# A change to a kernel

A Trainium2 kernel in raw Bass. Each change is traced through the code before it is run; then its result is given, and at the end why.

## The inputs

From the reference program:

~~~python
D_MODEL = 1024
BATCH = 1
SEQ = 256
DEPTH = 1
CHUNK = 64
N_ATTN_HEADS = 8
HEAD_DIM = 64
D_ATTN = N_ATTN_HEADS * HEAD_DIM
D_LRU = D_MODEL - D_ATTN
N_LRU_BLOCKS = 8
LRU_BLOCK = D_LRU // N_LRU_BLOCKS
CONV_WIDTH = 4
LRU_C = 8.0
N_IDX_HEADS = 8
IDX_DIM = 64
TOPK_MAX = 256
Q_BLOCK = 128
NUM_BUCKETS = 32
MAX_DISTANCE = 128
D_FF = 2816
N_MOD = 9
EPS = 1e-6
SPLIT_SIZES = (D_ATTN, D_ATTN, D_ATTN, N_IDX_HEADS * IDX_DIM, IDX_DIM, N_IDX_HEADS, D_LRU, D_LRU)
D_IN = sum(SPLIT_SIZES)
DEPTH_2 = 2
GRID_W = 64
CTX_LEN = 256
N_MIXERS = 3
ROPE_THETA = 10000.0
NEG_INF = -1e30
MLA_V = 64
MLA_HEADS = D_MODEL // MLA_V
MLA_NOPE = 64
MLA_ROPE = 32
MLA_QK = MLA_NOPE + MLA_ROPE
MLA_Q_LORA = 12 * MLA_V
MLA_KV_LORA = 4 * MLA_V
DIFF_HD = 64
DIFF_HEADS = D_MODEL // (2 * DIFF_HD)
DIFF_WIDTH = DIFF_HEADS * 2 * DIFF_HD
SWA_HD = 64
SWA_HEADS = D_MODEL // SWA_HD
SWA_KV_HEADS = 4
SWA_GROUP = SWA_HEADS // SWA_KV_HEADS
WINDOW = 128
PEER_HEADS = 8
PEER_KEYS = 128
def setup_inputs(seed=0):
    out = dict(first_inputs(seed))
    for name, value in second_inputs(seed + 1).items():
        if name != "x":
            out[name + "_2"] = value
    return out
def setup_inputs(seed=0):
    import zlib
    import numpy as np
    out = dict(_drawn_inputs(seed))
    spreads = {}
    factors = {'lru_conv_b': 3.784,
     'lru_b_a': 8.0,
     'lru_b_i': 8.0,
     'ffn2_post_g': 3.282,
     'norm_mix_2': 8.0,
     'norm_ffn_2': 4.815,
     'mla_g_cq_2': 8.0,
     'mla_g_ckv_2': 8.0,
     'mla_g_q_2': 8.0,
     'mla_g_k_2': 8.0,
     'diff_g_q_2': 8.0,
     'diff_g_k_2': 8.0,
     'diff_g_sub_2': 8.0}
    for name, (base, spread) in spreads.items():
        noise = np.random.default_rng([zlib.crc32(name.encode()), seed]).standard_normal(out[name].shape)
        drawn = base * np.exp(spread * noise) if base else spread * noise
        out[name] = jnp.asarray(drawn.astype(out[name].dtype))
    for name, factor in factors.items():
        out[name] = (out[name] * factor).astype(out[name].dtype)
    return out
~~~

## The kernel

This version passes the check below. Parts that the changes do not touch are left out, as marked.

~~~python
from contextlib import ExitStack
import itertools
import numpy as np
import concourse.bass as bass
from concourse import mybir
F32 = mybir.dt.float32
F32R = mybir.dt.float32r
U32 = mybir.dt.uint32
I32 = mybir.dt.int32
ALU = mybir.AluOpType
ACT = mybir.ActivationFunctionType
AX = mybir.AxisListType
P = 128
D = 1024
DT = D // P
SEQ = 256
# ... lines 17 to 31 left out
PEER_TOPK = 16
# ... lines 33 to 37 left out
RING = 4
# ... lines 39 to 42 left out
GATE_ROWS = (4, 4)
# ... lines 44 to 77 left out
    at, out = 0, {}
# ... lines 79 to 86 left out
        self.sem, self.base = sem, base
    def at(self, n):
        return n + self.base
# ... lines 90 to 96 left out
class Core:
# ... lines 98 to 100 left out
        self.xT = sb("xT", [P, DT, BOTH])
        self.hT = sb("hT", [P, DT, BOTH])
        self.ring = sb("ring", [P, RING, TILES * P])
# ... lines 104 to 111 left out
        self.rows = sb("rows", [P, N_ROWS])
# ... lines 113 to 141 left out
        self.chunk_products = self.sem("chunk_products")
# ... lines 143 to 153 left out
    def enter(self, eng, stage):
        if stage:
            eng.wait_ge(self.stage_done, stage)
    def col(self, name, i=0, n=None):
        at, width = COL_AT[name]
        n = width - i if n is None else n
        return self.cols[:, at + i:at + i + n]
    def row(self, name):
        at, width = ROW_AT[name]
# ... lines 163 to 165 left out
    def room(self, at, *shape, arena=None):
        n = int(np.prod(shape))
        assert at + n <= (2 * HALF_LEN if arena is self.half else ARENA), (at, shape)
        flat = (self.arena if arena is None else arena)[:, at:at + n]
        if len(shape) == 1:
            return flat
        names = "abcde"[:len(shape)]
        return flat.rearrange(f"p ({' '.join(names)}) -> p {' '.join(names)}",
                              **{c: s for c, s in zip(names[1:], shape[1:])})
# ... lines 175 to 178 left out
def each_chunk(eng, n, body, peel=RING):
# ... lines 180 to 191 left out
def first(f, n):
    return isinstance(f, int) and f < n
def one(i):
    return bass.ds(i, 1) if not isinstance(i, int) else slice(i, i + 1)
# ... lines 196 to 198 left out
    def __init__(self, k, g, n, at, bufs=2):
        self.k, self.g, self.n, self.bufs = k, g, n, bufs
# ... lines 201 to 277 left out
        self.load = k.count_of("small_loads", 16)
# ... lines 279 to 286 left out
        act.dma_start(k.rows[:], io["rows"]).then_inc(self.load.sem, 16)
        act.dma_start(k.xT[:, :, 0:SEQ], io["xT"]).then_inc(self.x_load.sem, 16)
# ... lines 289 to 317 left out
        self.row = k.room(0, 2, 512)
# ... lines 319 to 380 left out
class SideModulation:
# ... lines 382 to 400 left out
        for g, group in enumerate(self.groups):
# ... lines 402 to 416 left out
    def load(self, pool, g):
# ... lines 418 to 453 left out
        for b, which in blocks:
# ... lines 455 to 468 left out
class SideTurn:
    def __init__(self, side, g, ms, bank, blocks=(), layer=None, column=0):
        self.side, self.g, self.bank, self.blocks, self.layer = side, g, bank, blocks, layer
        self.column = column
        self.which = [i for i, (_, m, _, _) in enumerate(side.totals[g]) if m in ms]
# ... lines 474 to 477 left out
        side, k = self.side, self.side.k
# ... lines 479 to 486 left out
    def vector(self, dve):
        side, k = self.side, self.side.k
        dve.wait_ge(self.turned.sem, self.turned.at(1))
        for n, i in enumerate(self.which):
# ... lines 491 to 497 left out
            last = dve.tensor_tensor(out, turned, bias, ALU.add)
# ... lines 499 to 503 left out
def mean_root(k, act, sums_ready, T, width, root_ready, region=None):
# ... lines 505 to 507 left out
class Norm(Stage):
# ... lines 509 to 513 left out
        self.k, self.s, self.parts, self.high, self.before, self.after = k, k.stage(), parts, high, before, after
# ... lines 515 to 527 left out
    def scalar(self, act):
# ... lines 529 to 540 left out
        for t in range(DT):
            for lo, hi, _, shift in self.parts:
# ... lines 543 to 545 left out
                last = act.activation(out[:, t, lo:hi], k.hT[:, t, lo:hi], ACT.Identity, bias=shift[:, t:t + 1])
# ... lines 547 to 562 left out
        T = self.hi - self.lo
# ... lines 564 to 594 left out
    def __init__(self, k, gain, at, before, after=None):
        self.k, self.s, self.gain, self.before, self.after = k, k.stage(), gain, before, after
# ... lines 597 to 652 left out
        self.k, self.s, self.h, self.side, self.group = k, k.stage(), h, side, group
        self.w = SplitWeights(k, FIRST[name + "_up"], FT + FT // 2, 0)
        self.act = k.split_room(8192 + 2048, 2, FT, SEQ)
        at = 10240 + 2 * FT * SEQ
# ... lines 657 to 659 left out
        self.hidden = k.count_of("ffn_hidden", FT)
# ... lines 661 to 852 left out
class Recurrence:
    def __init__(self, k):
        self.k = k
        m, at = k.mix, 23040
# ... lines 857 to 861 left out
        self.gates = k.count_of("lru_gates", 1)
        self.steps = k.count_of("lru_steps", 10)
        self.acts = k.count_of("lru_acts", 10)
        self.sums = k.count_of("lru_sums", 1)
        self.sp = k.small[:, 16:64].rearrange("p (a b) -> p a b", b=4)
    def begin(self, dve):
        sp, lam = self.sp, self.k.col("lam")
# ... lines 869 to 892 left out
        sp, chain = self.sp, self.chain
# ... lines 894 to 916 left out
    def sigmoids(self, act, g):
# ... lines 918 to 921 left out
        for c in range(4):
            last = act.activation(out[:, c, :], k.ps[:, 4 + 2 * g + c // 2, (c % 2) * SEQ:(c % 2 + 1) * SEQ], ACT.Sigmoid,
# ... lines 924 to 928 left out
    def scale_gates(self, dve):
        t, sp = self.t, self.sp
        dve.wait_ge(self.acts.sem, self.acts.at(2))
        for c in range(4):
            last = dve.tensor_scalar(t["r"][:, c, :], t["r"][:, c, :], sp[:, 9, c:c + 1], None, ALU.mult)
        last.then_inc(self.steps.sem, 1)
        self.chain(dve.tensor_tensor(t["i"], t["i"], t["xc"], ALU.mult))
    def decays(self, act):
# ... lines 937 to 939 left out
        act.activation(t["a"], t["r"], ACT.Exp).then_inc(self.acts.sem, 1)
    def vector(self, dve, step):
        t, chain = self.t, self.chain
        if step == 0:
            dve.wait_ge(self.acts.sem, self.acts.at(4))
# ... lines 945 to 947 left out
        elif step == 6:
            dve.wait_ge(self.acts.sem, self.acts.at(5))
# ... lines 950 to 957 left out
    def scalar(self, act, u):
        t = self.t
        if u == 6:
            act.wait_ge(self.steps.sem, self.steps.at(3))
            act.activation(t["b"], t["b"], ACT.Sqrt).then_inc(self.acts.sem, 1)
        elif u == 14:
            act.wait_ge(self.steps.sem, self.steps.at(4))
            act.activation(t["sq"], t["h"], ACT.Square).then_inc(self.acts.sem, 1)
    def tensor(self, pe):
        k, t = self.k, self.t
        pe.wait_ge(self.acts.sem, self.acts.at(6))
# ... lines 969 to 971 left out
    def roots(self, act):
        k = self.k
        act.wait_ge(self.sums.sem, self.sums.at(1))
        act.activation(k.root[:, 0:SEQ], k.ps[:, 7, 0:SEQ], ACT.Sqrt, bias=k.eps[:, 0:1],
                       scale=1.0 / 512).then_inc(self.acts.sem, 1)
    def out(self, dve):
        k = self.k
        dve.wait_ge(self.acts.sem, self.acts.at(7))
# ... lines 980 to 986 left out
        at = 6656
# ... lines 988 to 1058 left out
    def __init__(self, q, keys, values, out, bias=None, weight=None, head=None, scale=None):
        self.scale = scale
        self.q, self.keys, self.values, self.out = q, keys, values, out
# ... lines 1062 to 1064 left out
class Attention(Stage):
    def __init__(self, k, units, at, turn=None, turned=None, beside=None, side=None, paired=False):
        self.paired = paired
        self.beside, self.side = beside, side
# ... lines 1069 to 1081 left out
        self.values = k.count_of("attn_values", n)
# ... lines 1083 to 1104 left out
    def copy_head(self, act, h, j):
# ... lines 1106 to 1111 left out
        act.activation(self.buf[0:d, h % 2, j, 0:w], k.ps[0:d, 7, 0:w], ACT.Copy).then_inc(self.head_copied.sem, 1)
    def copy_probs(self, act, u):
        k, n = self.k, self.units[u].n
        act.wait_ge(self.turns.sem, self.turns.at(u + 1))
        if u >= 2:
            act.wait_ge(self.values.sem, self.values.at(u - 1))
        act.activation(self.probsT[:, u % 2, 0:n], k.ps[:, 2 + u % 2, 0:n], ACT.Copy).then_inc(self.copies.sem, 1)
# ... lines 1119 to 1122 left out
    def tensor(self, pe):
# ... lines 1124 to 1149 left out
        def value(u):
# ... lines 1151 to 1157 left out
            mm.then_inc(self.values.sem, 1)
# ... lines 1159 to 1162 left out
        for step in range(-3, n):
# ... lines 1164 to 1203 left out
    def vector(self, dve):
# ... lines 1205 to 1221 left out
        def copy(u):
# ... lines 1223 to 1226 left out
            if u >= 2:
                dve.wait_ge(self.values.sem, self.values.at(u - 1))
            dve.tensor_copy(self.probsT[:, u % 2, 0:x.n], k.ps[:, 2 + u % 2, 0:x.n]).then_inc(self.copies.sem, 1)
        def out(u):
# ... lines 1231 to 1233 left out
            dve.wait_ge(self.values.sem, self.values.at(u + 1))
# ... lines 1235 to 1243 left out
        for step in range(-3, n):
# ... lines 1245 to 1266 left out
class TurnNormed(Stage):
# ... lines 1268 to 1275 left out
    def scalar(self, act):
# ... lines 1277 to 1285 left out
        for c in range(4):
            last = act.activation(m.mergedT[:, c, :], k.ps[:, c, 0:SEQ], ACT.Copy, scale=k.col("attn_g", c, 1))
        last.then_inc(self.moved.sem, 1)
# ... lines 1289 to 1307 left out
class OutProduct(Stage):
    def __init__(self, k, name, a):
        self.k, self.s, self.g, self.a = k, k.stage(), FIRST[name], a
    def wait_output(self, eng):
        eng.wait_ge(self.k.chunk_products, self.g + 4)
    def tensor(self, pe):
        k = self.k
        k.enter(pe, self.s)
        for c in range(4):
# ... lines 1317 to 1321 left out
            mm.then_inc(k.chunk_products, 1)
    def vector(self, dve):
        k = self.k
        k.enter(dve, self.s)
        dve.wait_ge(k.chunk_products, self.g + 4)
        dve.memset(k.small[:, 0:8], 0.0).then_inc(k.stage_done, 1)
class Store(Stage):
    def __init__(self, k, columns=SEQ):
        self.k, self.s, self.columns = k, k.stage(), columns
        self.stored = k.count_of("output_stored", 16)
    def scalar(self, act):
        k = self.k
        k.enter(act, self.s)
        act.dma_start(k.io["out"], k.xT[:, :, 0:self.columns]).then_inc(self.stored.sem, 16)
        act.wait_ge(self.stored.sem, self.stored.at(16))
class TokenProduct(Stage):
    def __init__(self, k, name, n_k, tiles, lhs, out, at=None, norm=None, steps={}, norm_rows={}, chain=None):
# ... lines 1339 to 1349 left out
    def tensor(self, pe):
# ... lines 1351 to 1354 left out
        for at, (n, t) in enumerate(quads):
# ... lines 1356 to 1372 left out
            if at % 4 == 3 or at == len(quads) - 1:
                mm.then_inc(self.w.used.sem if self.w else k.chunk_products, 1)
    def copies(self, eng, odd, split, step):
        k, done = self.k, 0
        for n, tiles in enumerate(self.tiles):
            last = ((n + 1) * self.n_k - 1) // 4
            if self.w:
# ... lines 1380 to 1383 left out
                self.w.wait_used(eng, last)
            else:
                step(n)
                eng.wait_ge(k.chunk_products, self.g + last + 1)
# ... lines 1388 to 1394 left out
    def scalar(self, act):
# ... lines 1396 to 1405 left out
        for out, src in self.copies(act, 0, lambda c: self.w.high(act, c, c), step):
            act.activation(out, src, ACT.Copy).then_inc(self.act_copied.sem, 1)
# ... lines 1408 to 1423 left out
class Latent(Stage):
    def __init__(self, k, latent, rope, side, gate):
        self.gate = gate
        self.k, self.s, self.g, self.side = k, k.stage(), FIRST["mla_down"], side
# ... lines 1428 to 1430 left out
    def tensor(self, pe):
# ... lines 1432 to 1440 left out
        mm.then_inc(k.chunk_products, 2)
# ... lines 1442 to 1447 left out
        for c in range(EARLY, 4):
            k.wait_chunk(pe, self.g + c)
            for j in range(2):
                if c == 3:
                    waited = (self.copied, 3) if j else (self.gate.added, 1)
# ... lines 1453 to 1456 left out
            mm.then_inc(k.chunk_products, 1)
    def scalar(self, act):
        k = self.k
        k.enter(act, self.s)
        def latents(c):
            act.wait_ge(k.chunk_products, self.g + c + 1)
# ... lines 1463 to 1467 left out
        act.activation(self.rope, k.ps[:, 7, 0:4 * MLA_ROPE].rearrange("p (q d) -> p q d", q=4),
                       ACT.Copy).then_inc(self.copied.sem, 1)
# ... lines 1470 to 1485 left out
class LatentNorm(Stage):
# ... lines 1487 to 1503 left out
    def scalar(self, act):
# ... lines 1505 to 1509 left out
        for t in range(6):
            act.wait_ge(self.normed.sem, self.normed.at(t + 1))
            act.activation(self.high[:, t, :], self.latent[:, t, :], ACT.Copy).then_inc(self.highs.sem, 1)
# ... lines 1513 to 1541 left out
        self.k, self.jobs, self.tmp_at, self.side = k, jobs, tmp_at, side
# ... lines 1543 to 1608 left out
class LatentHeads:
# ... lines 1610 to 1625 left out
    def group(self, j):
# ... lines 1627 to 1652 left out
        at = 64 * (j - 2)
# ... lines 1654 to 1686 left out
class TurnTokens(Stage):
# ... lines 1688 to 1704 left out
    def scalar(self, act):
        k = self.k
        k.enter(act, self.s)
        for c in range(DT):
            act.wait_ge(self.turned.sem, self.turned.at(c + 1))
            act.activation(self.high[:, c, :], k.ps[:, c, 0:P * self.a.shape[1]], ACT.Copy).then_inc(self.highs.sem, 1)
# ... lines 1711 to 1724 left out
class GatedProduct(Stage):
    def __init__(self, k, name, a, at, parts, side=None):
        self.k, self.s, self.a, self.parts, self.side = k, k.stage(), a, parts, side
# ... lines 1728 to 1737 left out
        T = self.a[0].shape[2]
# ... lines 1739 to 1754 left out
    def vector(self, dve):
# ... lines 1756 to 1761 left out
        for n in range(DT):
            self.w.wait_used(dve, n // 2)
            for lo, hi, gate in self.parts:
                last = dve.scalar_tensor_tensor(k.xT[:, n, lo:hi], k.ps[:, n, lo:hi], gate[:, n:n + 1],
                                                k.xT[:, n, lo:hi], ALU.mult, ALU.add)
            last.then_inc(self.x_ready.sem if n < DT - 1 else k.stage_done, 1)
# ... lines 1768 to 1788 left out
def mla_stages(k, side, mla_gate, peer_gain):
# ... lines 1790 to 1827 left out
    gate = lambda s: k.mod2[:, 0, 2 * DT:3 * DT, s]
# ... lines 1829 to 1831 left out
def diff_stages(k, normed, second_rest):
    q, keys, v = k.room(0, 2, 16, HD), k.room(2048, 4, 16, HD), k.room(6144, 4, D)
    out, turned = k.room(14336, 2, DIFF_HEADS, 2 * HD), k.room(16384, 2, 2, 512)
    rows = [x.rearrange("p t h d -> p t (h d)") for x in (q, keys)] + [v]
# ... lines 1836 to 1864 left out
class PeerQuery(Stage):
    def __init__(self, k, l, T, h, queries):
        self.k, self.s, self.T, self.h, self.q = k, k.stage(), T, h, queries
# ... lines 1868 to 1870 left out
    def tensor(self, pe):
        k, w = self.k, self.w
        early_products(pe, self.ready, w, self.h, lambda c, j: k.ps[:, 2 * c + j, 0:self.T], shared=False)
        def body(c, r, i):
            if first(c, EARLY):
                return
            w.wait(pe, c)
            if not first(c, 4):
                pe.wait_ge(self.copied.sem, c + self.copied.at(-3))
            for j in range(2):
                n = 0
                for t in range(DT):
                    for a, b in PARTS:
                        mm = pe.matmul(k.ps[:, 2 * (r % 4) + j, 0:self.T], w.tile(r, a, j * DT + t),
                                       self.h[b][:, t, :], start=n == 0, stop=n == 3 * DT - 1)
                        n += 1
            mm.then_inc(w.used.sem, 1)
        each_chunk(pe, 8, body)
    def scalar(self, act):
        k, w = self.k, self.w
        k.enter(act, self.s)
        if self.l == 0:
            act.dma_start(k.x_dram, k.xT[:]).then_inc(self.kept.sem, 16)
        def body(c, r, i):
            w.wait_used(act, c)
            w.high(act, c + 2, r + 2, i)
            act.activation(self.q[:, bass.ds(c * 2, 2), :], k.ps[:, 2 * (r % 4):2 * (r % 4) + 2, 0:self.T],
                           ACT.Copy).then_inc(self.copied.sem, 1)
# ... lines 1899 to 1905 left out
class PeerScores(Stage):
# ... lines 1907 to 1923 left out
    def scalar(self, act):
        k = self.k
        k.enter(act, self.s)
        act.activation(self.high_to, self.high.bitcast(F32), ACT.Copy).then_inc(self.moved.sem, 1)
        act.wait_ge(self.moved.sem, self.moved.at(1))
        for j in range(self.n):
            act.wait_ge(self.products.sem, self.products.at(j + 1))
            act.activation(self.scores[:, j, :, :].rearrange("p (b a) d -> p b (a d)", a=4),
                           k.ps[:, 4 * (j % 2):4 * (j % 2) + 4, :], ACT.Copy).then_inc(self.copied.sem, 1)
    def vector(self, dve):
# ... lines 1934 to 1937 left out
        dve.memset(k.small[:, 8:16], 0.0).then_inc(k.chunk_products, 1)
        dve.wait_ge(k.chunk_products, self.g + 1)
# ... lines 1940 to 1956 left out
class PeerTable(Stage):
    def __init__(self, k, l, T, half):
        self.k, self.s, self.l, self.T = k, k.stage(), l, T
        self.g, self.pairs = FIRST[f"peer{l}_{half}"], P // 2
        self.acts, self.gates = k.acts_dram[l], k.gates_dram[l]
# ... lines 1962 to 1964 left out
    def wait_loaded(self, eng, f, i, step):
        c = self.g + f
        eng.wait_ge(self.k.loaded[c % RING], i * (step // RING * 16) + 16 * (c // RING + 1))
# ... lines 1968 to 1970 left out
class GatheredHidden:
    def __init__(self, k, hidden):
        self.k, self.hidden = k, hidden
# ... lines 1974 to 1989 left out
        self.buffer, self.before, last, uses = [], [], {}, {}
# ... lines 1991 to 2015 left out
    def gpsimd(self, pool, pair):
        rows = self.k.io["u_rows"]
# ... lines 2018 to 2034 left out
    def indices(self, dve, chain):
        h = self.hidden
        rows, columns = h.routes[0][:, 0, :], h.routes[1][:, 0, :]
# ... lines 2038 to 2051 left out
    def dot(self, dve):
        s = self.taken
        if s == PAIRS:
            return
        self.taken += 1
        row = self.buffers[self.buffer[s]]
        landed = self.landed[self.buffer[s]]
# ... lines 2059 to 2067 stand in the diff
    N_BUFFERS = 7
    def __init__(self, k, hidden):
        self.k, self.hidden = k, hidden
        self.groups, self.n = P // SPREAD, SPREAD
        self.buffers = [k.room(23040 + D * i, D) for i in range(self.N_BUFFERS)]
# ... lines 2073 to 2104 left out
    def gpsimd(self, pool, pair):
        hidden, rows = self.hidden, self.k.io["u_rows"]
        first = hidden.route_pairs - 3
# ... lines 2108 to 2123 left out
    def indices(self, dve, chain):
        h = self.hidden
        rows, columns = h.routes[0][:, 0, :], h.routes[1][:, 0, :]
# ... lines 2127 to 2137 left out
    def dots_of(self, dve, lot):
        while self.taken < self.n and (self.lot_of[self.taken] <= lot):
# ... lines 2140 to 2142 left out
            row, landed = self.buffers[b], self.landed[b]
            dve.wait_ge(landed.sem, landed.at(16 * (s // self.N_BUFFERS + 1)))
            dve.scalar_tensor_tensor(row, row, 1.0, self.own, ALU.mult, ALU.mult, accum_out=self.dots[:, s:s + 1])\
               .then_inc(self.dotted.sem, 1)
    def weigh(self, dve):
        dve.wait_ge(self.gelu.sem, self.gelu.at(1))
        dve.tensor_tensor(self.dots, self.dots, self.weights, ALU.mult)
class PeerHidden(PeerTable):
    def __init__(self, k, l, T, scores, at):
        super().__init__(k, l, T, "u")
        dense = -(-T // P)
        n = self.n = (T + self.from_token) // P
        self.route_pairs, self.dense, self.tokens = ROUTE_PAIRS[l], slice(n - dense, n), GATE_BLOCK[l]
        self.block_lots, self.per_pair = self.tokens // LOT, LOTS_PER_PAIR[l]
        HC = 2 * PEER_HEADS
# ... lines 2158 to 2164 stand in the diff
        self.hot_columns, self.hot_rows = half(at, 2, LOT // 2, P, 2), half(at + 1024, 2, 2, LOT // 2, P, 2)
        flat = k.ps_half[:, 6:8, :].rearrange("p b n -> p (b n)")
        self.parts = [flat[:, i * dense * P:(i + 1) * dense * P] for i in range(4)]
        self.first_dense = dense * P - T
        self.block = k.room(at + 4096, 2, P, self.tokens)
        self.scores = scores
        at = iter(np.cumsum([at + n * HC * P, 256, 256, 256, 2048, 128, 128, 128, 128, 128, 128, 2048, 512, 512, 512]).tolist())
# ... lines 2172 to 2178 left out
        self.nth = half(eq + 1280, PEER_TOPK, 2)
# ... lines 2180 to 2184 left out
        self.merged = l == 1
# ... lines 2186 to 2195 left out
        self.gelus = k.count_of("peer_gelus", 2 * self.pairs)
        self.acts_stored = [k.count_of(f"peer_acts_stored{b}", 16 * self.pairs // self.bufs) for b in range(2 * self.bufs)]
# ... lines 2198 to 2204 left out
        self.gather = SpreadHidden(k, self) if l else GatheredHidden(k, self)
# ... lines 2206 to 2213 left out
        self.stored = [k.count_of(f"gate_stored{i}", self.stores[i]) for i in range(2)]
    def lots_of(self, T):
        return T // LOT
    def walk(self, eng, body, between=None, lots=None, after=None):
# ... lines 2218 to 2229 left out
        if body:
            walk(eng, self.lots_to, self.pairs, 4, body)
    def on_dve(self, c):
        if not self.merged:
            return False
        return c >= self.lots_to or c >= self.route_pairs and (c - self.route_pairs) % 4 == 3
    def sync(self, sp, load):
        k = self.k
        def body(c, f, i, step, halves=(0, 1)):
            if halves[0] == 0:
                self.next_load(sp, c, f, load)
            for j in halves:
                sp.wait_ge(self.gelus.sem, c * 2 + self.gelus.at(j + 1))
                b = f % self.bufs
# ... lines 2244 to 2249 stand in the diff
            groups = slice(n * (P // PIECES // each), (n + 1) * (P // PIECES // each))
            sp.dma_start(self.gates[:, groups, b, :],
                         self.block[:, b % 2, rows, :].rearrange("column (group row) t -> column group (row t)", row=each))\
              .then_inc(self.stored[b % 2].sem, 16)
        each = PIECES // self.block_lots
        def lots(n):
            done = n + 1
            if done % self.block_lots == 0:
                sp.wait_ge(self.copied.sem, self.copied.at(done * self.copies))
            if done >= self.block_lots:
                for m in range(each):
                    piece(done % self.block_lots * each + m, done // self.block_lots - 1)
        def after():
            for n in range(each, PIECES):
                piece(n, self.T // self.tokens - 1)
        self.walk(sp, body, lots=lots, after=after)
    def scalar(self, act):
        k = self.k
        k.enter(act, self.s)
        def high(j, f, i, step):
            if j == 0:
                self.wait_loaded(act, f, i, step)
            act.activation(self.u[:, 2 * (f % 2) + j, 0, :], self.raw(f)[:, j, :], ACT.Copy).then_inc(self.u_high.sem, 1)
        def body(c, f, i, step, halves=(0, 1)):
            for j in halves:
                act.wait_ge(self.u_products.sem, c * 2 + self.u_products.at(j + 1))
                b = f % self.bufs
                if not first(c, self.bufs):
                    stored = self.acts_stored[2 * b + j]
# ... lines 2279 to 2290 stand in the diff
                    src = k.ps[:, j, 0:self.T]
                act.activation(out, src.rearrange("p (x t) -> p x t", x=out.shape[1]), ACT.Gelu)\
                   .then_inc(self.gelus.sem, 1)
                if more and (not self.merged or isinstance(c, int) and self.route_pairs <= c < self.lots_to):
                    high(j, f + 2, i, step)
            if isinstance(c, int) and c == self.route_pairs - 2:
                act.wait_ge(self.shifted.sem, self.shifted.at(1))
                act.activation(self.routes[2], self.routes[2], ACT.Exp).then_inc(self.exps.sem, 1)
        def half_lot(n, bank):
            b = n // self.block_lots
            if bank == 0:
                act.wait_ge(self.products.sem, self.products.at(n + 1))
                if n % self.block_lots == 0 and b >= 2:
                    act.wait_ge(self.stored[b % 2].sem, self.stored[b % 2].at(b // 2 * 16 * PIECES))
            at = n % self.block_lots * LOT + bank * LOT // 2
            out = self.block[:, b % 2, :, at:at + LOT // 2].rearrange("p row t -> p t row")
            act.activation(out, k.ps[:, 2 + bank, :].rearrange("p (t row) -> p t row", row=P),
                           ACT.Copy, scale=1.0 / GATE_SCALE).then_inc(self.copied.sem, 1)
        def lots(n):
            b = n // self.block_lots
            act.wait_ge(self.products.sem, self.products.at(n + 1))
            if n % self.block_lots == 0 and b >= 2:
                act.wait_ge(self.stored[b % 2].sem, self.stored[b % 2].at(b // 2 * 16 * PIECES))
            at = n % self.block_lots * LOT
            out = self.block[:, b % 2, :, at:at + LOT].rearrange("p row (b t) -> p b t row", b=2)
            act.activation(out, k.ps[:, 2:4, :].rearrange("p b (t row) -> p b t row", row=P),
                           ACT.Copy, scale=1.0 / GATE_SCALE).then_inc(self.copied.sem, 1)
        if self.merged:
            act.activation(self.ident_split, k.ident, ACT.Copy).then_inc(self.ident_made.sem, 1)
# ... lines 2320 to 2322 left out
        self.walk(act, body, lots=None if self.merged else lots)
        self.gather.scalar(act)
    def gpsimd(self, pool):
        k = self.k
        k.enter(pool, self.s)
        def body(c, f, i, step):
            for j in range(2):
                pool.wait_ge(self.u_high.sem, c * 2 + self.u_high.at(j + 1))
                if c and self.on_dve(c - 1):
                    pool.wait_ge(k.chunk_products, c + self.g)
                high, low = self.u[:, 2 * (f % 2) + j, 0, :], self.u[:, 2 * (f % 2) + j, 1, :]
                pool.tensor_tensor(low, self.raw(f)[:, j, :], high.bitcast(F32), ALU.subtract)\
                    .then_inc(k.chunk_products if j else self.u_low.sem, 1)
# ... lines 2336 to 2339 left out
    def tensor(self, pe):
# ... lines 2341 to 2360 left out
        def body(c, f, i, step, halves=(0, 1)):
            for j in halves:
                if j == 0:
                    pe.wait_ge(self.u_low.sem, c + self.u_low.at(1))
                else:
                    pe.wait_ge(k.chunk_products, c + (self.g + 1))
                if not first(c, 1):
                    pe.wait_ge(self.gelus.sem, c * 2 + self.gelus.at(j - 1))
                if self.merged:
                    merged_products(c, f, j).then_inc(self.u_products.sem, 1)
                    if isinstance(c, int) and c == self.pairs - 1 and j:
                        fix(c * 2 + 1, 1)
                    continue
                n = 0
                for t in range(DT):
                    for a, b in PARTS:
                        mm = pe.matmul(k.ps[:, j, 0:self.T], self.u[:, 2 * (f % 2) + j, a, t * P:(t + 1) * P],
                                       self.h[b][:, t, :], start=n == 0, stop=n == 3 * DT - 1)
                        n += 1
                mm.then_inc(self.u_products.sem, 1)
# ... lines 2381 to 2413 left out
    def route(self, dve, chain, j, pause):
# ... lines 2415 to 2425 left out
        gate = self.routes[2][:, j, :].rearrange("p (h t) -> p h t", t=t)
# ... lines 2427 to 2433 left out
        for place, c, out in ((self.ha, 0, self.routes[0]), (self.hb, 1, self.routes[1])):
            places = place.rearrange("p h (k two) -> p (h k) two", two=2).unsqueeze(1).to_broadcast([P, t, h * t // 2, 2])
            chain(dve.tensor_tensor(equal, places, self.nth.unsqueeze(2).to_broadcast([P, t, h * t // 2, 2]), ALU.is_equal))
            values = self.f[:, c].rearrange("p a h two -> p (a h) two").unsqueeze(2).to_broadcast([P, t * h, t // 2, 2])
# ... lines 2438 to 2441 left out
    def vector(self, dve):
# ... lines 2443 to 2445 left out
        gather = self.gather
# ... lines 2447 to 2453 left out
        gate = self.routes[2].rearrange("p j (h t) -> p (j h) t", t=PEER_TOPK)
# ... lines 2455 to 2460 left out
        rows, columns, gates = (route[:, self.dense, :] for route in self.routes)
# ... lines 2462 to 2470 left out
        dve.scalar_tensor_tensor(parts[2], gates, GATE_SCALE, parts[1], ALU.mult, ALU.subtract).then_inc(self.cut.sem, 1)
        dve.wait_ge(self.turns.sem, self.turns.at(1))
        def lots(n):
# ... lines 2474 to 2491 left out
            else:
                for _ in range(1 + q):
                    gather.dot(dve)
        def u_lows(c):
            for j in range(2):
                dve.wait_ge(self.u_high.sem, self.u_high.at(2 * c + j + 1))
                dve.wait_ge(k.chunk_products, c + self.g)
                high, low = self.u[:, 2 * (c % 2) + j, 0, :], self.u[:, 2 * (c % 2) + j, 1, :]
                dve.tensor_tensor(low, self.raw(c)[:, j, :], high.bitcast(F32), ALU.subtract)\
                   .then_inc(k.chunk_products if j else self.u_low.sem, 1)
        self.walk(dve, None, lots=lots)
        if self.merged:
# ... lines 2504 to 2509 stand in the diff
                    *zip(self.stored, self.stores))
class GatheredValues:
    def __init__(self, k, values, hidden):
        self.k, self.hidden = k, hidden
# ... lines 2514 to 2517 left out
        self.rows = k.io["weights"].rearrange("k p (two n) -> (k p two) n", two=2)
        self.first = FIRST_CHUNK["peer0_v"] * P * 2 * D
# ... lines 2520 to 2522 left out
    def load(self, pool, upto):
# ... lines 2524 to 2531 left out
    def add(self, dve, upto):
        for s in range(self.taken, upto):
            b = s % self.n
            row = self.buffers[b].rearrange("p (a n) -> p a n", n=SEQ)
# ... lines 2536 to 2544 left out
class SpreadValues:
    def __init__(self, k, values, hidden):
        self.k, self.hidden = k, hidden
# ... lines 2548 to 2551 left out
        self.rows = k.io["weights"].rearrange("k p (two n) -> (k p two) n", two=2)
        self.first = FIRST_CHUNK["peer1_v"] * P * 2 * D
# ... lines 2554 to 2556 left out
    def load(self, pool, upto):
# ... lines 2558 to 2568 left out
    def add(self, dve, upto):
        for s in range(self.taken, upto):
            row = self.buffers[s % self.n]
# ... lines 2572 to 2580 left out
class PeerValues(PeerTable):
    def __init__(self, k, l, T, hidden, side=None):
        super().__init__(k, l, T, "v")
        self.side = side
        self.hidden = hidden
        n = self.pairs
        self.v = k.split_room(0, 2, 2, 2 * D)
        self.weighted = k.split_room(8192, 2, 2, 2, T)
        rows = self.rows = GATE_ROWS[l]
        self.gate = k.room(8192 + 8 * T, 2, rows * T)
        self.act = k.room(8192 + 8 * T + 2 * rows * T, 2, 2, T)
        self.tokens = GATE_BLOCK[l]
        self.gather = SpreadValues(k, self, hidden.gather) if l else GatheredValues(k, self, hidden.gather)
        self.back = None if l else k.count_of("x_back", 16)
        self.tile_done = k.count_of("peer_v_tile_done", DT) if l else None
        self.gate_loaded = [k.count_of(f"peer_gate_loaded{p}", 16 * n // rows) for p in range(2)]
        self.act_loaded = [k.count_of(f"peer_act_loaded{p}", 8 * n) for p in range(2)]
        self.v_high = k.count_of("peer_v_high", n)
        self.weighed = k.count_of("peer_weighed", n)
# ... lines 2600 to 2632 stand in the diff
            act.activation(self.v[:, f % 2, 0, :], k.ring[:, (self.g + f) % RING, :], ACT.Copy).then_inc(self.v_high.sem, 1)
            act.wait_ge(self.weighed.sem, c + self.weighed.at(1))
            act.activation(self.weighted[:, f % 2, 0, :, :], self.act[:, f % 2, :, :], ACT.Copy).then_inc(self.w_high.sem, 1)
        walk(act, 0, self.pairs // 2, 4, body)
# ... lines 2637 to 2666 stand in the diff
            self.gather.add(dve, PAIRS)
            self.finish(dve, (self.back, 16), (self.products, self.pairs))
        else:
# ... lines 2670 to 2676 stand in the diff
        if self.side:
            self.k.enter(pool, self.s)
            work, loads = self.side.work[self.side.SECOND], self.side.loads(pool, self.side.SECOND)
            ends = np.cumsum([len(ops) for _, ops in work]).tolist()
            issued = 0
            for c in range(self.pairs):
                while issued < len(work) and (issued < 4 or ends[issued - 4] <= ends[-1] * (c + 1) // self.pairs):
                    next(loads)
                    issued += 1
                self.gather.load(pool, 2 * c)
        else:
            self.k.enter(pool, self.s)
# ... lines 2689 to 2701 stand in the diff
                              start=first(c, 1) and j == 0, stop=True, skip_group_check=True)
                    mm = pe.matmul(both[:, 1, :], self.v[:, f % 2, 1, at], self.weighted[:, f % 2, 0, j, :], start=False,
                                   stop=True, skip_group_check=True)
                    if last and j:
                        gather = self.gather
                        pe.wait_ge(gather.added.sem, gather.added.at(gather.rows_total + 1))
                        pe.matmul(k.ps[:, t, 2 * self.T:2 * self.T + SPREAD], gather.total[:, t * P:(t + 1) * P],
                                  gather.selector, start=True, stop=True, skip_group_check=True)\
                          .then_inc(self.tile_done.sem, 1)
# ... lines 2711 to 2718 stand in the diff
                                       stop=True, skip_group_check=True)
            mm.then_inc(self.products.sem, 1)
        walk(pe, 0, self.pairs, 4, body)
class PeerAdd(Stage):
    def __init__(self, k, parts, gathered):
# ... lines 2724 to 2737 left out
    def vector(self, dve):
# ... lines 2739 to 2741 left out
        for c in range(DT):
            for lo, hi, gate in self.parts:
                last = dve.scalar_tensor_tensor(k.xT[:, c, lo:hi], k.ps[:, c, lo:hi], gate[:, c:c + 1],
                                                k.xT[:, c, lo:hi], ALU.mult, ALU.add)
            last.then_inc(self.x_ready.sem if c < DT - 1 else k.stage_done, 1)
class PeerAddSpread(Stage):
    def __init__(self, k, gate, values):
        self.k, self.s, self.gate, self.values = k, k.stage(), gate, values
        self.x_steps = k.count_of("peer_x_steps", 2 * DT)
    def vector(self, dve):
        k, values, T = self.k, self.values, self.values.T
# ... lines 2753 to 2755 left out
        for c in range(DT):
            dve.wait_ge(values.tile_done.sem, values.tile_done.at(c + 1))
# ... lines 2758 to 2766 left out
def peer_stages(k, l, side=None, gate=None):
    T = BOTH if l == 0 else SEQ
    parts = [(0, SEQ, k.coef2[:, l, 1, 0, :], k.mod2[:, l, 3 * DT:4 * DT, 0], k.mod2[:, l, 5 * DT:, 0]),
             (SEQ, BOTH, k.coef2[:, l, 1, 1, :], k.mod2[:, l, 3 * DT:4 * DT, 1], k.mod2[:, l, 5 * DT:, 1])][:T // SEQ]
    queries = k.room(0, 16, T)
    high = k.split_room(8192, DT, T)
    work = 10752
    scores = k.room(work, T // P, 2 * PEER_HEADS, P)
# ... lines 2775 to 2781 stand in the diff
def more_inputs(a):
    bucket = _bucket_onehot().argmax(0)
    place = np.arange(SEQ)[None, None, :] - np.arange(P)[:, None, None] - P * np.arange(2)[None, :, None] + SEQ - 1
    table = np.asarray(a["rel_bias"])[bucket[place]]
# ... lines 2786 to 2793 left out
def load_chunks(sp, start, end, load):
    head = min(end, max(MOD_HEAD, -(-start // RING) * RING))
    rounds = (end - head) // RING
# ... lines 2797 to 2804 left out
def program(nc, io):
    with ExitStack() as ctx:
# ... lines 2807 to 2810 left out
        side = SideModulation(k)
# ... lines 2812 to 2816 left out
        after = 18944
# ... lines 2818 to 2871 left out
        with nc.Block() as block:
            @block.sync
            def _(sp):
                mixer = FIRST["w_in"]
                def load(c, slot):
                    if not first(c, RING):
                        sp.wait_ge(k.chunk_products, c - (RING - 1))
# ... lines 2879 to 2916 left out
def _stream(a):
# ... lines 2918 to 2920 left out
    def ffn(n):
        gate, up = _feature_tiles(a[f"ffn{n}_w_gate"][0]), _feature_tiles(a[f"ffn{n}_w_up"][0])
# ... lines 2923 to 2997 left out
def kernel(**inputs):
# ... lines 2999 to 3003 left out
    io = {n: nc.dram_tensor(f"in_{n}", v.shape, F32, kind="ExternalInput").ap() for n, v in arrays.items()}
    io["out"] = nc.dram_tensor("out", (P, DT, SEQ), F32, kind="ExternalOutput").ap()
# ... lines 3006 to 3009 left out
~~~

## The check

Each version is built for the chip and then run in the instruction-level simulator with its race detector on. The run must end, and the outputs must be finite and agree with the reference within bounds. A version can fail by a data race, a semaphore race, a deadlock, NaN or inf, wrong values, a read of memory that it has not written, or a refusal by the build. The simulator fills memory that was never written with NaN and refuses most reads of bytes that still belong to an earlier tile.

## Change 1, to the kernel above

~~~diff
--- before.py
+++ after.py
@@ -2059,9 +2059,10 @@
         dve.wait_ge(landed.sem, landed.at(self.landings[s]))
         dve.scalar_tensor_tensor(row, row, 1.0, self.own, ALU.mult, ALU.mult, accum_out=self.dots[:, s:s + 1])\
            .then_inc(self.dotted.sem, 1)
-    def weigh(self, dve):
+    def dots_left(self, dve):
         while self.taken < PAIRS:
             self.dot(dve)
+    def weigh(self, dve):
         dve.wait_ge(self.gelu.sem, self.gelu.at(1))
         dve.tensor_tensor(self.dots, self.dots, self.hidden.routes[2][:, 0, :], ALU.mult)
 class SpreadHidden:
@@ -2158,7 +2159,7 @@
         self.u = k.split_room(0, 4, 2, DT * P)
         self.bufs = 2
         self.act = [k.room(8192, 2, 3, P), k.xT[:, 0:6, 0:P].rearrange("p (j x) t -> p j x t", j=2)] if l == 0 else\
-            [k.room(8192 + b * 2 * T, 2, 1, T) for b in range(2)]
+            [k.xT[:, 2 + 2 * b:4 + 2 * b, SEQ:SEQ + T].rearrange("p j (x t) -> p j x t", x=1) for b in range(2)]
         half = lambda at, *shape: k.room(2 * (at - HALF_AT), *shape, arena=k.half)
         self.places, self.ident_half = half(9216, P, 2), half(9344, P)
         self.route_parts = [half(9408 + dense * P // 2 * i, dense, P) for i in range(4)]
@@ -2244,6 +2245,8 @@
                 act = self.act[b][:, j]
                 sp.dma_start(self.acts[one(c * 2 + j)].rearrange("a p (x t) -> p (a x) t", x=act.shape[1]), act)\
                   .then_inc(self.acts_stored[2 * b + j].sem, 16)
+            if isinstance(c, int) and c == self.pairs - 2:
+                self.values.first_loads(sp)
         def piece(n, b):
             rows = slice(n * (P // PIECES), (n + 1) * (P // PIECES))
             each = GATE_ROWS[self.l]
@@ -2279,12 +2282,16 @@
                     act.wait_ge(stored.sem, (c - b) * (16 // self.bufs) + stored.at(0))
                 out = self.act[b][:, j]
                 more = not isinstance(c, int) or c + 2 < self.pairs
+                if isinstance(c, int) and c == self.pairs - 1 and not self.merged:
+                    (self.values.first_weighted_high if j else self.values.first_high)(act)
                 if self.merged:
                     act.activation(self.corrections[j], k.ps[:, j, 0:self.T], ACT.Copy).then_inc(self.corrected.sem, 1)
                     if isinstance(c, int) and self.route_pairs <= c < self.lots_to:
                         half_lot(c - self.route_pairs, j)
                     elif more:
                         high(j, f + 2, i, step)
+                    elif c == self.pairs - 1:
+                        (self.values.first_weighted_high if j else self.values.first_high)(act)
                     act.wait_ge(self.fixed.sem, c * 2 + self.fixed.at(j + 1))
                     src = k.ps[:, j, self.T:2 * self.T]
                 else:
@@ -2504,6 +2511,9 @@
             for c in range(self.lots_to, self.pairs):
                 u_lows(c)
                 gather.dots_of(dve, c - self.route_pairs)
+        else:
+            gather.dots_left(dve)
+        self.values.weigh(dve, 0, 0, 0, 4)
         gather.weigh(dve)
         self.finish(dve, (self.gelus, 2 * self.pairs),
                     *((stored, 16 * self.pairs // self.bufs) for stored in self.acts_stored),
@@ -2600,33 +2610,47 @@
         self.w_high = k.count_of("peer_w_high", n)
         self.w_low = k.count_of("peer_w_low", n)
         self.products = k.count_of("peer_v_products", n - 1 if l else n)
-    def sync(self, sp, load):
+    def gate_load(self, sp, c, f):
+        sp.dma_start(self.gate[:, f % 2, :], self.gates[:, one(c)].rearrange("p group n t -> p (group n t)"))\
+          .then_inc(self.gate_loaded[f % 2].sem, 16)
+    def pair_loads(self, sp, c, f):
+        sp.dma_start(self.act[:, f % 2, :, :], self.acts[bass.ds(c * 2, 2)].rearrange("two p t -> p two t"))\
+          .then_inc(self.act_loaded[f % 2].sem, 16)
+    def wait_gelus(self, pe):
+        pe.wait_ge(self.hidden.gelus.sem, self.hidden.gelus.at(2 * self.pairs))
+    def first_loads(self, sp):
         for stored, n in zip(self.hidden.stored, self.hidden.stores):
             sp.wait_ge(stored.sem, stored.at(n))
         for stored in self.hidden.acts_stored:
             sp.wait_ge(stored.sem, stored.at(16 * (self.pairs // self.hidden.bufs - 2)))
+        for c in range(2):
+            self.gate_load(sp, c, c)
+            self.pair_loads(sp, c, c)
+    def first_high(self, act):
+        self.wait_loaded(act, 0, 0, 4)
+        act.activation(self.v[:, 0, 0, :], self.k.ring[:, self.g % RING, :], ACT.Copy).then_inc(self.v_high.sem, 1)
+    def first_weighted_high(self, act):
+        for j in range(2):
+            stored = self.hidden.acts_stored[j]
+            act.wait_ge(stored.sem, stored.at(16 * self.pairs // self.hidden.bufs))
+        act.wait_ge(self.weighed.sem, self.weighed.at(1))
+        act.activation(self.weighted[:, 0, 0, :, :], self.act[:, 0, :, :], ACT.Copy).then_inc(self.w_high.sem, 1)
+    def sync(self, sp, load):
         pairs_of = self.rows // 2
-        def gate_load(c, f):
-            sp.dma_start(self.gate[:, f % 2, :], self.gates[:, one(c)].rearrange("p group n t -> p (group n t)"))\
-              .then_inc(self.gate_loaded[f % 2].sem, 16)
-        def pair_loads(c, f):
-            sp.dma_start(self.act[:, f % 2, :, :], self.acts[bass.ds(c * 2, 2)].rearrange("two p t -> p two t"))\
-              .then_inc(self.act_loaded[f % 2].sem, 16)
         def body(c, f, i, step):
             self.next_load(sp, c, f, load)
             if not isinstance(c, int) or c + 2 < self.pairs:
                 sp.wait_ge(self.w_low.sem, c + self.w_low.at(1))
-                pair_loads(c + 2, f)
+                self.pair_loads(sp, c + 2, f)
             if f % pairs_of == pairs_of - 1 and (not isinstance(c, int) or c + 2 * pairs_of < self.pairs):
-                gate_load(i * (step // pairs_of) + (f // pairs_of + 2), f // pairs_of)
-        for c in range(2):
-            gate_load(c, c)
-            pair_loads(c, c)
+                self.gate_load(sp, i * (step // pairs_of) + (f // pairs_of + 2), f // pairs_of)
         walk(sp, 0, self.pairs, 4, body)
     def scalar(self, act):
         k = self.k
         k.enter(act, self.s)
         def body(c, f, i, step):
+            if first(c, 1):
+                return
             self.wait_loaded(act, f, i, step)
             if not first(c, 2):
                 act.wait_ge(self.products.sem, c + self.products.at(-1))
@@ -2637,30 +2661,34 @@
         if self.back:
             act.dma_start(k.xT[:], k.x_dram).then_inc(self.back.sem, 16)
         walk(act, self.pairs // 2, self.pairs, 4, body)
+    def weigh(self, dve, c, f, i, step):
+        k = self.k
+        par = f % 2
+        nth = i * (step // 2 * 16) + (f // 2 + 1) * 16
+        group = f * 2 // self.rows
+        gate_loaded = self.gate_loaded[group % 2]
+        dve.wait_ge(gate_loaded.sem, i * (step // self.rows * 16) + gate_loaded.at((group // 2 + 1) * 16))
+        dve.wait_ge(self.act_loaded[par].sem, nth + self.act_loaded[par].at(0))
+        act = self.act[:, par, :, :].rearrange("p two (n t) -> p two n t", t=self.tokens)
+        of = f * 2 % self.rows
+        gate = self.gate[:, group % 2, :].rearrange("p (n row t) -> p row n t", row=self.rows, t=self.tokens)[:, of:of + 2]
+        dve.tensor_tensor(act, act, gate, ALU.mult).then_inc(self.weighed.sem, 1)
+        dve.wait_ge(self.v_high.sem, c + self.v_high.at(1))
+        if first(c, 1):
+            dve.wait_ge(k.chunk_products, self.g)
+        dve.tensor_tensor(self.v[:, par, 1, :], k.ring[:, (self.g + f) % RING, :],
+                          self.v[:, par, 0, :].bitcast(F32), ALU.subtract).then_inc(k.chunk_products, 1)
+        dve.wait_ge(self.w_high.sem, c + self.w_high.at(1))
+        dve.tensor_tensor(self.weighted[:, par, 1, :, :], self.act[:, par, :, :], self.weighted[:, par, 0, :, :].bitcast(F32),
+                          ALU.subtract).then_inc(self.w_low.sem, 1)
     def vector(self, dve):
         k = self.k
         k.enter(dve, self.s)
-        def body(c, f, i, step):
-            par = f % 2
-            nth = i * (step // 2 * 16) + (f // 2 + 1) * 16
-            group = f * 2 // self.rows
-            gate_loaded = self.gate_loaded[group % 2]
-            dve.wait_ge(gate_loaded.sem, i * (step // self.rows * 16) + gate_loaded.at((group // 2 + 1) * 16))
-            dve.wait_ge(self.act_loaded[par].sem, nth + self.act_loaded[par].at(0))
-            act = self.act[:, par, :, :].rearrange("p two (n t) -> p two n t", t=self.tokens)
-            of = f * 2 % self.rows
-            gate = self.gate[:, group % 2, :].rearrange("p (n row t) -> p row n t", row=self.rows, t=self.tokens)[:, of:of + 2]
-            dve.tensor_tensor(act, act, gate, ALU.mult).then_inc(self.weighed.sem, 1)
-            dve.wait_ge(self.v_high.sem, c + self.v_high.at(1))
-            dve.tensor_tensor(self.v[:, par, 1, :], k.ring[:, (self.g + f) % RING, :],
-                              self.v[:, par, 0, :].bitcast(F32), ALU.subtract).then_inc(k.chunk_products, 1)
-            dve.wait_ge(self.w_high.sem, c + self.w_high.at(1))
-            dve.tensor_tensor(self.weighted[:, par, 1, :, :], self.act[:, par, :, :], self.weighted[:, par, 0, :, :].bitcast(F32),
-                              ALU.subtract).then_inc(self.w_low.sem, 1)
         if self.side:
             self.side.begin(dve, self.side.SECOND)
             for c in range(self.pairs):
-                body(c, c, 0, 4)
+                if c:
+                    self.weigh(dve, c, c, 0, 4)
                 self.side.run(self.side.total * (c + 1) // self.pairs)
                 if c:
                     self.gather.add(dve, 2 * c)
@@ -2670,7 +2698,8 @@
             self.gather.select(dve)
             n = self.gather.rows_total
             for c in range(self.pairs):
-                body(c, c, 0, 4)
+                if c:
+                    self.weigh(dve, c, c, 0, 4)
                 self.gather.add(dve, n * c // (self.pairs - 4) if c < self.pairs - 4 else n)
             self.finish(dve)
     def gpsimd(self, pool):
@@ -2689,13 +2718,16 @@
             self.gather.load(pool, self.gather.rows_total)
     def tensor(self, pe):
         k = self.k
-        k.enter(pe, self.s)
+        first_order = [(j, t) for t in (*range(2, DT), 0, 1) for j in range(2)]
         def body(c, f, i, step):
             pe.wait_ge(k.chunk_products, c + (self.g + 1))
             pe.wait_ge(self.w_low.sem, c + self.w_low.at(1))
             if self.l:
                 last = isinstance(c, int) and c == self.pairs - 1
-                for j, t in [(j, t) for t in range(DT) for j in range(2)] if last else itertools.product(range(2), range(DT)):
+                by_tile = [(j, t) for t in range(DT) for j in range(2)]
+                for j, t in by_tile if last else first_order if first(c, 1) else itertools.product(range(2), range(DT)):
+                    if first(c, 1) and (j, t) == (0, 0):
+                        self.wait_gelus(pe)
                     both = k.ps[:, t, 0:2 * self.T].rearrange("p (two t) -> p two t", two=2)
                     at = slice(j * D + t * P, j * D + (t + 1) * P)
                     pe.matmul(both, self.v[:, f % 2, 0, at], self.weighted[:, f % 2, :, j, :],
@@ -2711,8 +2743,9 @@
                 if not last:
                     mm.then_inc(self.products.sem, 1)
                 return
-            for j in range(2):
-                for t in range(DT):
+            for j, t in first_order if first(c, 1) else itertools.product(range(2), range(DT)):
+                    if first(c, 1) and (j, t) == (0, 0):
+                        self.wait_gelus(pe)
                     for n, (a, b) in enumerate(PARTS):
                         mm = pe.matmul(k.ps[:, t, self.from_token:self.from_token + self.T], self.v[:, f % 2, a, j * D + t * P:j * D + (t + 1) * P],
                                        self.weighted[:, f % 2, b, j, :], start=first(c, 1) and j == 0 and n == 0,
@@ -2775,7 +2808,7 @@
     before = [Norm(k, [p[:4] for p in parts], high, after=gate), PeerQuery(k, l, T, (high, k.hT_split[:, :, 0:T]), queries),
               PeerScores(k, l, T // P, high, queries, scores)]
     hidden = PeerHidden(k, l, T - (SPREAD if l else GATHERED), scores, work)
-    values = PeerValues(k, l, hidden.T, hidden, side)
+    values = hidden.values = PeerValues(k, l, hidden.T, hidden, side)
     return before + [
             hidden, values,
             PeerAddSpread(k, parts[0][4], values) if l else PeerAdd(k, [(a, b, g) for a, b, _, _, g in parts], values.gather)]
~~~

### Trace

**Step 1. The hunks.**
- `weigh` in the layer-0 gather loses its remaining-dots loop, which becomes `dots_left`.
- The layer-1 `act` buffers move from arena 8192.. to `k.xT[:, 2+2b:4+2b, SEQ:SEQ+T]`.
- `PeerHidden.sync` calls `values.first_loads` at `c == pairs - 2`.
- `PeerHidden.scalar` calls `first_high` (j=0) and `first_weighted_high` (j=1) at the last pair, with one branch per layer kind.
- `PeerHidden.vector` runs `dots_left` (layer 0), then `values.weigh(dve, 0, 0, 0, 4)`, then `gather.weigh`.
- `PeerValues` gets these helpers. `scalar` skips c=0, `vector` skips c=0, and `sync` loses its own waits and two first loads.
- `PeerValues.tensor` drops `k.enter(pe, self.s)`, orders pair 0 by `first_order`, and waits on gelus before bank 0.
- `peer_stages` sets `hidden.values`.

**Step 2. Sizes.** `pairs` is 64. Layer-0 T is 384, from the act shape `2, 3, P`. Hidden `u` is 0..8192. Pair 62 (f%2=0) uses 0..4096 and pair 63 uses 4096..8192. Values `v[:, 0]` is 0..4096. `weighted` starts at 8192, and its slot 0 is 8192..9728 in layer 0. The gate is 11264..14336 and act is 14336..17408. In layer 1 these end at 8192+20T, below 8192+5120 = 13312.

**Step 3. Does `first_high` overwrite live `u`?** It writes 0..2048 at c=63, j=0, after ACT waited `u_products` for 127. PE matmuls complete in program order, so pair 62 is finished. Its lows preceded its products. The DVE low at 2048..4096 waits `v_high` 1, which carries that order. This is closed by `act.wait_ge(self.u_products.sem, c * 2 + ...)`.

**Step 4. Does `weighted` slot 0 hit hidden act?** In layer 0, act[0] is 8192..8960, the store source of pair 62. `first_weighted_high` waits `acts_stored[0]` and `[1]` at 16*64/2 = 512, so both halves of pair 62 are in DRAM. act[1] lies in xT. In layer 1 both buffers formerly occupied 8192..8192+4T, and pair 63 uses b=1 at this very point. The hunk moves them to xT columns from SEQ on, where tiles 2..5 are disjoint by b. Layer-1 norm parts are cut to `[:T // SEQ]`, and the output stores only 0:SEQ, so no printed line needs those context columns afterwards. `p j (x t)` with x=1 gives [P,1,T] per j, which both ACT and the DMA accept.

**Step 5. `first_loads` at c=62 on SP.** The `stored` waits need every gate piece issued. The printed tail of `walk` puts the pairs from `lots_to` last, so the pieces precede them, though the line calling `after` is left out. For `acts_stored` the wait is 16*(32-2) = 480. ACT waited (61-1)*8 = 480 before writing pair 61 and 62*8 = 496 before pair 62. Both buffers therefore have their first 30 stores wholly landed before SP arrives. The Trainium skill's DMA page warns that two DMAs in flight can jointly fill one count. Here each buffer is reused only after its previous full count, so no mixture can satisfy 480 early. Pairs 0 and 1 are in DRAM.

**Step 6. What do those loads overwrite?** They formerly followed gelus 128; now they follow gelus 126. In layer 0 the destinations 11264..17408 overlay the scores, hot tables and block (14848..). All are dead once `stored` is full, because stores follow copies and copies follow products. Routing tables start at 10752+8192 = 18944, beyond the loads. In layer 1, tables start at 14848, also beyond. Among the remaining live objects at pair 63 are `self.corrections` and `ident_split`, whose addresses are in left-out lines. The new act begins at xT tile 2, so tiles 0 and 1 are left free of it, but that does not prove where they are. Gather buffers were already allowed to be unread when SP loaded in the old order, since the old remaining dots ran without any SP wait.

**Step 7. Gather buffers against `weighted`.** Layer-0 buffers may lie under 8192..11264. DVE finishes `dots_left` before its in-place multiply, and ACT's `weighted` write waits `weighed` 1. So every dot precedes it. Layer-1 buffers begin at 23040.

**Step 8. Is there a cycle?** At c=63, j=1, ACT waits for `weighed`. DVE needs gate and act loads from SP at c=62, which need gelus 126, already issued. DVE's dots need gathers from Pool; Pool's pair-63 lows need `u_high` 128, made at c=61. DVE then waits `v_high`, made by ACT at c=63, j=0, and `chunk_products` at `self.g`, met by pair 63's low. ACT at j=0 needs that half's product. In layer 1 it then waits `fixed` 127. PE obtains `corrected` before ACT's helper call, so neither helper blocks the fix. `w_high` is issued before the last gelu, and `gather.gelu` comes after both; DVE asks for it only after `weigh`. No cycle appears.

**Step 9. Ring and load.** v chunk 0 follows u chunk 63. Its load waits `chunk_products, c - (RING - 1)`, i.e. pair 60's low, and is issued by SP ahead of pair 63. `wait_loaded(act, 0, 0, 4)` resolves to 16*(g//4+1). The low subtract increments `chunk_products` from g to g+1 only after `dve.wait_ge(k.chunk_products, self.g)`, so Pool's last increment cannot mix with it.

**Step 10. PE without `enter`.** Pair 0 waits `chunk_products` g+1 and `w_low` 1. `w_low` follows DVE's routing reads, and through `w_high` also ACT's lot copies from banks 2 and 3. Banks 2..7 are therefore quiet. Banks 0 and 1 still feed ACT for pair 63; `first_order` visits (0,2),(1,2),...,(1,7), then (0,0), where `wait_gelus` needs 128. Bank 1 comes after it. Per bank, j=0 precedes j=1, so the `start` flag clears once and accumulation holds in both layers. The gelu waited for does not depend on PE values work.

**Step 11. Middle and last trips.** Values SP at c=0 waits `w_low` 1 before loading pair 2 into act slot 0, whose readers are done. Pair 1's `v[:, 1]` at 4096.. is written after `k.enter(act, self.s)`, hence after pair 63. Pairs 60..63 are loaded after `w_low` of late pairs, behind DVE's finish on full `acts_stored`. `v_high`, `weighed`, `w_high` and `w_low` still total 64: one early, 63 in the stage. The `c + 2 < pairs` tests imply that the last pairs are unrolled with int c, so each helper is emitted.

**Step 12. Weighing.** No printed line yields a fault. The riskiest access is the gate and act load at pair 62, closed for block and stores by `sp.wait_ge(stored.sem, stored.at(n))`. The unseen place of the layer-1 corrections leaves a residual chance of a data race. The forecast is a pass.

Verdict before the run: it passes the check (chance of passing: 77 in 100).

### Result

The version passed the check. It also gave the right result on a Trainium2 chip.

## Why change 1 passed

A near version failed with a semaphore race:

~~~text
SemaphoreRace: DVE (I-10647) increments semaphore 105:chunk_products from 179 to 180 and is not ordered after PE (I-22243)'s wait for it >= 179, which can be met by Pool (I-2367) (incremented it to 179) and also by this update: on hardware the wait may pass after either.
~~~

From that version to this one:

~~~diff
--- before.py
+++ after.py
@@ -2675,4 +2675,6 @@
         dve.tensor_tensor(act, act, gate, ALU.mult).then_inc(self.weighed.sem, 1)
         dve.wait_ge(self.v_high.sem, c + self.v_high.at(1))
+        if first(c, 1):
+            dve.wait_ge(k.chunk_products, self.g)
         dve.tensor_tensor(self.v[:, par, 1, :], k.ring[:, (self.g + f) % RING, :],
                           self.v[:, par, 0, :].bitcast(F32), ALU.subtract).then_inc(k.chunk_products, 1)
~~~

It holds because pair 0's DVE subtraction, now issued inside the layer-0 hidden stage, waits for that stage's last `chunk_products` increment before making its own. `vector` calls `self.values.weigh(dve, 0, 0, 0, 4)`, whose `v_high` wait can be met by `first_high`. ACT issues that at the last pair with j=0, after only the first half's product. Pool may still be computing the second half's low part, which ends in `.then_inc(k.chunk_products if j else self.u_low.sem, 1)`. PE waits for that increment before its second-half product.

The near version lacks only `if first(c, 1): dve.wait_ge(k.chunk_products, self.g)`. Its message shows PE waiting for 179, Pool incrementing to 179, and a DVE update to 180 not ordered after that wait. The DVE instruction is likely the subtraction in `weigh`; Pool as the other party fits layer 0, and `self.g` then equals 179. With the wait, DVE's increment cannot come before Pool's, so it cannot stand in for it. The rule behind the message: an increment that could also meet a wait must be ordered after that wait or after the increments that the wait counted.

In the kernel before the change, the subtraction stood behind `k.enter(dve, self.s)`. In layer 1 the last low parts are DVE's own, from `u_lows`, issued ahead of `weigh`.

The trace in hindsight. The forecast was right. Step 9 decided it: it quoted `dve.wait_ge(k.chunk_products, self.g)` and said that Pool's last increment cannot mix with DVE's. Step 12 ranked the early gate and act load as riskier, but the near run broke at the place of step 9. Step 2 is false in "act is 14336..17408": the buffer holds 2*2*384 = 1536 elements and ends at 15872. Step 6 repeats it in "11264..17408", which should be 11264..15872; the smaller range does not change its conclusion. Step 5 rested on the left-out call of `after`, and step 6 on the left-out places of `corrections` and `ident_split`. The pass shows no fault there in the simulated run, and the chip run gave the right result.

To carry over. When a stage's first increment of a shared, counting semaphore is moved into the stage before, check that it is ordered after every earlier increment by another engine that a pending wait still relies on, or after that wait itself.
